# A change to a kernel

A Trainium2 kernel in raw Bass. Each change is traced through the code before it is run; then its result is given, and at the end why.

## The inputs

From the reference program:

~~~python
D_MODEL = 1024
BATCH = 1
SEQ = 1024
DEPTH = 1
DEC_BATCH = 1
DEC_SEQ = 256
PAST_LEN = 128
F32 = jnp.float32
HEAD_DIM = 64
MIX_WIDTH = D_MODEL
N_HEADS_A = MIX_WIDTH // (2 * HEAD_DIM)
WIDTH_A = N_HEADS_A * HEAD_DIM
N_HEADS_B = MIX_WIDTH // (2 * HEAD_DIM)
N_KV_B = N_HEADS_B // 4
WIDTH_B = N_HEADS_B * HEAD_DIM
KV_WIDTH_B = N_KV_B * HEAD_DIM
IN_COLS = 3 * WIDTH_A + WIDTH_B + 2 * KV_WIDTH_B
SPLITS = (WIDTH_A, 2 * WIDTH_A, 3 * WIDTH_A, 3 * WIDTH_A + WIDTH_B, 3 * WIDTH_A + WIDTH_B + KV_WIDTH_B)
DILATED_PATTERNS = ((128, 1), (512, 4), (2048, 16))
ROPE_THETA = 500000.0
ROPE_DIMS_A = HEAD_DIM // 4
AXIAL_THETA = 10000.0
GRID_W = 64
Q_BLOCK = 128
N_GROUPS = 4
EXPERTS_PER_GROUP = 8
N_EXPERTS = N_GROUPS * EXPERTS_PER_GROUP
TOP_K_IN_GROUP = 2
D_EXPERT = D_MODEL // 2
MOE_BLOCK = 128
EPS = 1e-6
NEG = -1e30
kernel_name = 'hybrid_dilated_axial_hmoe_encoder'
_drawn_inputs = setup_inputs
def setup_inputs(seed: int = 0) -> dict:
    key = jax.random.key(seed)
    ks = jax.random.split(key, 26)
    D = D_MODEL
    nrm = jax.random.normal
    return {
        'x_prompt': nrm(ks[0], (BATCH, SEQ, D), F32),
        'x_sample': nrm(ks[1], (DEC_BATCH, DEC_SEQ, D), F32),
        'c_prompt': nrm(ks[2], (BATCH, D), F32),
        'c_sample': nrm(ks[3], (DEC_BATCH, D), F32),
        'ln1_g': 1.0 + 0.05 * nrm(ks[4], (DEPTH, D), F32),
        'ln2_g': 1.0 + 0.05 * nrm(ks[5], (DEPTH, D), F32),
        'w_ada': 0.5 * D ** -0.5 * nrm(ks[6], (DEPTH, D, 6 * D), F32),
        'b_ada': 0.02 * nrm(ks[7], (DEPTH, 6 * D), F32),
        'w_in': D ** -0.5 * nrm(ks[8], (DEPTH, D, IN_COLS), F32),
        'w_out': MIX_WIDTH ** -0.5 * nrm(ks[9], (DEPTH, MIX_WIDTH, D), F32),
        'qn_g': 1.0 + 0.05 * nrm(ks[10], (DEPTH, HEAD_DIM), F32),
        'kn_g': 1.0 + 0.05 * nrm(ks[11], (DEPTH, HEAD_DIM), F32),
        'on_a_g': 1.0 + 0.05 * nrm(ks[12], (DEPTH, WIDTH_A), F32),
        'on_b_g': 1.0 + 0.05 * nrm(ks[13], (DEPTH, WIDTH_B), F32),
        'w_rg': D ** -0.5 * nrm(ks[14], (DEPTH, D, N_GROUPS), F32),
        'b_rg': 0.01 * nrm(ks[15], (DEPTH, N_GROUPS), F32),
        'w_re': D ** -0.5 * nrm(ks[16], (DEPTH, D, N_EXPERTS), F32),
        'b_re': 0.01 * nrm(ks[17], (DEPTH, N_EXPERTS), F32),
        'w1': D ** -0.5 * nrm(ks[18], (DEPTH, N_EXPERTS, D, D_EXPERT), F32),
        'w3': D ** -0.5 * nrm(ks[19], (DEPTH, N_EXPERTS, D, D_EXPERT), F32),
        'w2': D_EXPERT ** -0.5 * nrm(ks[20], (DEPTH, N_EXPERTS, D_EXPERT, D), F32),
        'lnf_g': 1.0 + 0.05 * nrm(ks[21], (D,), F32),
        'w_adaf': 0.5 * D ** -0.5 * nrm(ks[22], (D, 2 * D), F32),
        'b_adaf': 0.02 * nrm(ks[23], (2 * D,), F32),
    }
def setup_inputs(seed=0):
    import zlib
    import numpy as np
    out = dict(_drawn_inputs(seed))
    spreads = {}
    factors = {'ln1_g': 4.974,
     'ln2_g': 3.299,
     'qn_g': 8.0,
     'kn_g': 8.0,
     'on_a_g': 4.43,
     'on_b_g': 4.625,
     'b_rg': 37.895,
     'b_re': 8.0}
    for name, (base, spread) in spreads.items():
        noise = np.random.default_rng([zlib.crc32(name.encode()), seed]).standard_normal(out[name].shape)
        drawn = base * np.exp(spread * noise) if base else spread * noise
        out[name] = jnp.asarray(drawn.astype(out[name].dtype))
    for name, factor in factors.items():
        out[name] = (out[name] * factor).astype(out[name].dtype)
    return out
~~~

## The kernel

This version passes the check below. Parts that the changes do not touch are left out, as marked.

~~~python
from contextlib import ExitStack
import numpy as np
import concourse.bass as bass
from concourse import mybir
F32 = mybir.dt.float32
F32R = mybir.dt.float32r
BF16 = mybir.dt.bfloat16
I32 = mybir.dt.int32
ALU = mybir.AluOpType
ACT = mybir.ActivationFunctionType
AX = mybir.AxisListType
P = 128
D = 1024
KC = D // P
S0, S1 = 1024, 256
T = S0 + S1
# ... lines 17 to 36 left out
class Steps:
    def __init__(self, eng, sem):
        self.eng, self.sem, self.base, self.n = eng, sem, 0, 0
# ... lines 40 to 47 left out
    def leave(self, times):
# ... lines 49 to 61 stand in the diff
        return self.ctx.enter_context(self.nc.psum_tensor(f"{self.prefix}_{name}", list(shape), dt))
    def sem(self, name):
        self.owned.append(self.nc.alloc_semaphore(f"{self.prefix}_{name}"))
        return self.owned[-1]
    def sems(self, name, n):
        return [self.sem(f"{name}{i}") for i in range(n)]
def make_identity(nc, eng, ident, sem):
    eng.memset(ident[:], 0.0).then_inc(sem, 1)
# ... lines 70 to 81 stand in the diff
        pc = m.ps("pc")
# ... lines 83 to 85 left out
        (c_loaded, silued, id_made, cT_ready, cT_copied, ring_used, hi_ready, lo_ready, row_ready,
# ... lines 87 to 93 stand in the diff
            for n in range(NC + NWC):
# ... lines 95 to 100 left out
                w, width = (w_ada, D) if n < NC else (w_in, WHALF)
                sp.dma_start(ring[:, n % NR, 0:width], w.rearrange("(p k) n -> p k n", k=KC)[:, k, v * width:(v + 1) * width]
                             ).then_inc(ring_loaded[n % NR], 16)
                if n == NC + NWC - 6:
                    sp.wait_ge(row_stored, 32)
                    first.load_tiles(sp, x_all, rope_tab, qn_g, kn_g)
                    first.load_mods(sp, mods, 0)
        @block.gpsimd
        def _(pool):
            for v in range(NV):
                pool.dma_start(row[:, v, :], b_ada[v * D:(v + 1) * D].unsqueeze(0).to_broadcast([2, D])).then_inc(bias_loaded[v], 16)
            pool.dma_start(norm_w[:], ln1_g[:].unsqueeze(0).to_broadcast([2, D])).then_inc(norm_w_loaded, 16)
            pool.memset(ident[:], 0.0).then_inc(id_made, 1)
            pool.wait_ge(id_made, 1)
            pool.affine_select(out=ident[:], in_=ident[:], compare_op=ALU.not_equal, fill=1.0, base=0,
                               pattern=[[-1, 2]], channel_multiplier=1).then_inc(id_made, 1)
            pool.wait_ge(row_ready, 1)
            pool.dma_start(mods[:, 0, :], row[:, 0, :]).then_inc(row_stored, 16)
            pool.wait_ge(scaled, 1)
            pool.dma_start(mods[:, 1, :], row[:, 1, :]).then_inc(row_stored, 16)
            pool.wait_ge(row_stored, 32)
        @block.scalar
        def _(act):
            act.wait_ge(c_loaded, 16)
            act.activation(c_sb[:], c_sb[:], ACT.Silu).then_inc(silued, 1)
            for n in range(NWC):
# ... lines 127 to 129 left out
                act.copy(w_hi[:, k, half * WHALF:(half + 1) * WHALF], ring[:, i % NR, :]).then_inc(hi_ready, 1)
        @block.vector
        def _(dve):
            dve.memset(cT[:], 0.0).then_inc(pad_made, 1)
            dve.wait_ge(pad_made, 1)
            dve.wait_ge(cT_ready, 1)
            dve.tensor_copy(cT[:, 0:2 * KC], pc[:, 0:2 * KC]).then_inc(cT_copied, 1)
# ... lines 137 to 144 left out
            for n in range(NWC):
# ... lines 146 to 148 left out
                dve.tensor_tensor(w_lo[:, k, cols], ring[:, (NC + n) % NR, :], w_hi[:, k, cols].bitcast(F32), ALU.subtract).then_inc(lo_ready, 1)
        @block.tensor
        def _(pe):
            pe.wait_ge(silued, 1)
            pe.wait_ge(id_made, 2)
            for k in range(KC):
                mm = pe.transpose(pc[:, 2 * k:2 * k + 2], c_sb[:, k:D:KC], ident[:])
            mm.then_inc(cT_ready, 1)
            pe.wait_ge(cT_copied, 1)
            for n in range(NC):
                v, k = divmod(n, KC)
                pe.wait_ge(ring_loaded[n % NR], 16 * (n // NR + 1))
                for j in range(D // HALF):
                    mm = pe.matmul(pm[v][:, j * HALF:(j + 1) * HALF], cT[:, 2 * k:2 * k + 2], ring[:, n % NR, j * HALF:(j + 1) * HALF],
                                   start=(k == 0), stop=(k == KC - 1))
                mm.then_inc(ring_used, 1)
class First:
    def __init__(self, m):
        self.x, self.rope = m.sb("x", [P, 2, D]), m.sb("rope", [P, 2, 160])
        self.a1, self.sh1, self.gqk = m.sb("a1", [P, D]), m.sb("sh1", [P, D]), m.sb("gqk", [P, 2, HD])
        self.x_loaded, self.rope_loaded = m.sems("x_loaded", 2), m.sems("rope_loaded", 2)
        self.mods_loaded = m.sem("mods_loaded")
    def load_tiles(self, sp, x_all, rope_tab, qn_g, kn_g):
        for t in range(2):
            sp.dma_start(self.x[:, t, :], x_all[t * P:(t + 1) * P, :]).then_inc(self.x_loaded[t], 16)
            sp.dma_start(self.rope[:, t, :], rope_tab[t * P:(t + 1) * P, :]).then_inc(self.rope_loaded[t], 16)
        sp.dma_start(self.gqk[:, 0, :], qn_g[:].unsqueeze(0).to_broadcast([P, HD])).then_inc(self.mods_loaded, 16)
        sp.dma_start(self.gqk[:, 1, :], kn_g[:].unsqueeze(0).to_broadcast([P, HD])).then_inc(self.mods_loaded, 16)
# ... lines 177 to 186 stand in the diff
        hT_hi, hT_lo = m.sb("hT_hi", [P, 2, KC, P], F32R), m.sb("hT_lo", [P, 2, KC, P], F32R)
# ... lines 188 to 190 left out
        ident = m.sb("ident", [P, P])
# ... lines 192 to 198 left out
        (const_made, ss_ready, ms_ready, rstd_ready, h_mul, h_ready, tp_ready, hi_ready, hT_ready, reduced,
# ... lines 200 to 206 stand in the diff
        vectors = [(w_ada, b_ada, v * D, {4: ln2_g}.get(v)) for v in range(2, 6)] + [(w_adaf, b_adaf, 0, None), (w_adaf, b_adaf, D, lnf_g)]
# ... lines 208 to 216 left out
        ring_used, scaled, norm_w_loaded, row_stored = (
            m.sem(n) for n in ("ring_used", "scaled", "norm_w_loaded", "row_stored"))
        moved = m.sb("moved", [2, CW])
        group_added, group_moved = m.sem("group_added"), m.sem("group_moved")
        def tiles(eng, body):
            for t in range(NT):
                body(t, t % 2, t // 2, int(t + 1 >= NT0), t == LAST)
        def order(last):
            return (3, 4, 0, 1, 2) if last else (0, 1, 2, 3, 4)
        stores = [(q_dram, 0, WA), (k_dram, 0, WA), (v_dram, 0, VA), (q_dram, WA, WA)]
        @block.sync
        def _(sp):
            def load_x(t, b):
                sp.dma_start(x[:, b, :], x_all[bass.ts(t, P), :]).then_inc(x_loaded[b], 16)
            def load_rope(t, b):
                sp.dma_start(rope[:, b, :], rope_tab[bass.ts(t, P), :]).then_inc(rope_loaded[b], 16)
# ... lines 233 to 251 left out
            def store_row(i):
# ... lines 253 to 257 left out
                sp.dma_start(mods[:, 2 + v, part * CW:(part + 1) * CW], row[:, i % 2, :]).then_inc(row_stored, 16)
# ... lines 259 to 262 left out
            def body(t, b, u, s_next, last):
# ... lines 264 to 270 left out
                for n in order(last):
# ... lines 272 to 279 left out
                    if n == 4:
                        sp.wait_ge(staged[4], t + 2)
                        sp.dma_start(k_dram[bass.ts(t, P), WA:WA + 128], stage[:, 1536:1664]).then_inc(stored[4], 16)
                        sp.dma_start(v_dram[bass.ts(t, P), VA:VA + 128], stage[:, 1664:1792]).then_inc(stored[4], 16)
# ... lines 284 to 477 left out
class Ahead:
    def __init__(self, m):
        self.raw, self.ident = m.sb("raw", [P, NRAW, D]), m.sb("ident", [P, P])
        self.gain = m.sb("gain", [P, KC])
        self.raw_loaded, self.w_loaded = m.sems("raw_loaded", NRAW), m.sems("w_loaded", KC)
        self.o_loaded, self.x_loaded, self.gain_loaded = m.sems("o_loaded", 2), m.sems("x_loaded", 2), m.sem("gain_loaded")
    def load_weights(self, sp, w_out, on_a_g, on_b_g, x_all):
        half = P // 2
        sp.dma_start(self.gain[0:half, :], on_a_g.rearrange("(p k) -> p k", k=KC)).then_inc(self.gain_loaded, 16)
        sp.dma_start(self.gain[half:P, :], on_b_g.rearrange("(p k) -> p k", k=KC)).then_inc(self.gain_loaded, 16)
        for k in range(KC):
            sp.dma_start(self.raw[:, k, :], w_out.rearrange("(p k) n -> p k n", k=KC)[:, k, :]).then_inc(self.w_loaded[k], 16)
        for t in range(2):
            sp.dma_start(self.raw[:, KC + 2 + t, :], x_all[t * P:(t + 1) * P, :]).then_inc(self.x_loaded[t], 16)
# ... lines 492 to 498 stand in the diff
    PAD = 64
    KW = PAD + S0 + PAD + S1
# ... lines 501 to 507 stand in the diff
        parts_q = m.sb("parts_q", [P, 2, NT, 2, HD], F32R)
        qT, kT, kL = m.sb("qT", [P, 2, T], F32R), m.sb("kT", [P, 2, KW], F32R), m.sb("kL", [P, 2, KW], F32R)
# ... lines 510 to 520 left out
                 "exped", "tp_ready", "pT_kept", "pv_ready", "o_kept")
        (id_made, id_ready, zeros_made, pads_made, zeros_stored, counts_loaded, v_loaded, kv_loaded, qb_loaded, k_hi, q_hi,
# ... lines 523 to 529 stand in the diff
                   (1, "low", 4), (None, "k", NT0), (None, "low", NT0)]
        def turns_at(i):
# ... lines 532 to 535 left out
        def _(sp):
            def load_heads(hp):
                cols = slice(hp * P, (hp + 1) * P)
                sp.dma_start(k[:, :, cols], k_dram[:, cols].rearrange("(t p) n -> p t n", p=P)).then_inc(k_loaded[hp], 16)
                sp.dma_start(q[:, :, cols], q_dram[:, cols].rearrange("(t p) n -> p t n", p=P)).then_inc(q_loaded[hp], 16)
            load_heads(0)
            sp.dma_start(counts.rearrange("p n w -> p (n w)"), count_tab).then_inc(counts_loaded, 16)
            va = v_dram[:, 0:VA]
# ... lines 544 to 558 left out
            for h in range(NHA):
                b = h % 2
                if h == 2:
                    sp.wait_ge(k_lo, 2)
                    sp.dma_start(k[:, :, 0:P], k_dram[:, WA:WA + P].rearrange("(t p) n -> p t n", p=P)).then_inc(kv_loaded, 16)
                    sp.wait_ge(q_lo, 2)
                    sp.dma_start(q[:, :, 0:P], v_dram[:, VA:VA + P].rearrange("(t p) n -> p t n", p=P)).then_inc(kv_loaded, 16)
                if h == 4:
                    sp.wait_ge(q_lo, 4)
                    sp.dma_start(q[:, 0:4, P:2 * P], q_dram[0:P, WA:2 * WA].rearrange("p (t n) -> p t n", n=P)).then_inc(qb_loaded, 16)
# ... lines 569 to 578 left out
        def _(pool):
# ... lines 580 to 591 left out
            for kv in range(NKVB):
                pool.wait_ge(b_hi, 2 * kv + 1)
                pool.tensor_tensor(parts_k[:, kv, :, 2, :], k[:, :, kv * HD:(kv + 1) * HD], parts_k[:, kv, :, 0, :].bitcast(F32), ALU.subtract
                                   ).then_inc(b_lo, 1)
                if kv == 0:
                    pool.wait_ge(b_hi, 2)
                    pool.tensor_tensor(parts_b[:, :, 1, :].rearrange("p (t a) d -> p t a d", a=2), q[:, 0:4, P:2 * P].rearrange("p t (a d) -> p t a d", d=HD),
                                       parts_b[:, :, 0, :].rearrange("p (t a) d -> p t a d", a=2).bitcast(F32), ALU.subtract).then_inc(b_lo, 1)
# ... lines 600 to 605 left out
        def _(act):
# ... lines 607 to 616 left out
            def split_hi_b(kv):
                act.wait_ge(kv_loaded, 32)
                act.wait_ge(turned, NGR * (NHA - 1 + kv))
# ... lines 620 to 622 left out
                if kv == 0:
                    act.wait_ge(qb_loaded, 16)
                    act.copy(parts_b[:, :, 0, :].rearrange("p (t a) d -> p t a d", a=2), q[:, 0:4, P:2 * P].rearrange("p t (a d) -> p t a d", d=HD)).then_inc(b_hi, 1)
# ... lines 626 to 629 left out
            def keep_turned(h, i):
# ... lines 631 to 639 left out
                if what == 0:
                    act.copy(kT[:, h % 2, c:c + w * P], gp[n % 2][:, 0:w * P]).then_inc(turn_kept, 1)
                else:
                    act.copy(kL[:, h % 2, c:c + w * P], gp[n % 2][:, 0:w * P]).then_inc(turn_kept, 1)
            def keep_turned_b(i):
                n = NGR * NHA + i
                kv, what, t0 = TURNS_B[i]
                act.wait_ge(turned, n + 1)
                if what == "q":
                    act.copy(qT_b[:].rearrange("p h t -> p (h t)"), gp[n % 2][:]).then_inc(turn_kept, 1)
# ... lines 650 to 653 left out
                else:
                    act.copy(dst[:, kv, t0 * P:(t0 + 4) * P], gp[n % 2][:]).then_inc(turn_kept, 1)
            def exp(n):
# ... lines 657 to 689 left out
        def _(dve):
            dve.wait_ge(id_made, 2)
            dve.tensor_copy(ident[:], ident_f[:]).then_inc(id_ready, 1)
            dve.tensor_tensor(fold[:], ident_f[:, 0:HD], ident_f[:, HD:P], ALU.add).then_inc(id_ready, 1)
# ... lines 694 to 736 left out
        def _(pe):
# ... lines 738 to 752 left out
            def turn_b(i):
                n = NGR * NHA + i
                kv, what, t0 = TURNS_B[i]
                pe.wait_ge(b_lo, 2 if what == "q" else 1 if kv == 0 else 3)
# ... lines 757 to 818 left out
            for n in range(LAST):
# ... lines 820 to 828 left out
                        turn_b(j)
# ... lines 830 to 836 stand in the diff
    MAIN = [tile < NT0 for tile in TILES]
    UNITS = [(t, kv) for t in range(NT) for kv in range(NKVB)]
# ... lines 839 to 845 left out
        return sum(MAIN[:t])
# ... lines 847 to 853 stand in the diff
        p_hi, p_lo = m.sb("p_hi", [P, 2, NT0, G, P], F32R), m.sb("p_lo", [P, 2, NT0, G, P], F32R)
# ... lines 855 to 868 left out
         o_ready, gapped, weighted, summed, rsum_ready, merged, lowest) = (m.sem(n) for n in names)
# ... lines 870 to 876 stand in the diff
                SHARED.append((n, "fold", u - 2))
            SHARED += [(n, "q", w) for w in range(1, NU) if FIRST_OF[w] - 3 == n]
        SHARED += [(LAST, "fold", NU - 2), (LAST + 1, "fold", NU - 1)]
# ... lines 880 to 888 left out
        def _(sp):
            def load_q(t):
                sp.dma_start(q[:, t % 2, :], q_dram[TILES[t] * P:(TILES[t] + 1) * P, WA:2 * WA]).then_inc(q_loaded[t % 2], 16)
# ... lines 892 to 900 left out
            for t in range(NT):
# ... lines 902 to 911 left out
                sp.dma_start(o_dram[TILES[t] * P:(TILES[t] + 1) * P, 0:WA], o[:, t % 2, 0, :]).then_inc(joined[t % 2], 16)
# ... lines 913 to 916 left out
                sp.dma_start(o_dram[TILES[t] * P:(TILES[t] + 1) * P, WA:2 * WA], o[:, t % 2, 1, :]).then_inc(stored[t % 2], 16)
# ... lines 918 to 967 left out
        def _(act):
            def exp(n):
# ... lines 970 to 999 left out
            def keep_oT(u):
                act.wait_ge(pv_ready, u + 1)
                if u >= 2:
                    act.wait_ge(used, TURN["fold", u - 2] + 1)
# ... lines 1004 to 1018 left out
        def _(dve):
# ... lines 1020 to 1043 left out
            def take_o(u):
                t, kv = UNITS[u]
# ... lines 1046 to 1110 left out
        def _(pe):
            def scores(n):
                u, hh = STEPS[n]
                t, kv = UNITS[u]
# ... lines 1115 to 1138 left out
            def values(u, part, of):
                n_ch, c0 = chunks(u)
                kv = UNITS[u][1]
# ... lines 1142 to 1154 left out
            def use(kind, u):
# ... lines 1156 to 1166 left out
                else:
                    t, kv = UNITS[u]
                    if t and kv == 0:
                        pe.wait_ge(q_lo, t)
                    for j in range(G):
                        mm = pe.transpose(gp[:, j * P:(j + 1) * P].bitcast(F32R),
                                          parts[t % 2][:, kv * G + j].rearrange("p a d -> p (a d)"), ident[:])
# ... lines 1174 to 1187 left out
                        values(u - 1, hh, G)
# ... lines 1189 to 1199 stand in the diff
        wraw, o, x = ring[:, 0:KC, :], ring[:, KC:KC + 2, :], ring[:, KC + 2:KC + 4, :]
# ... lines 1201 to 1203 left out
        h2 = m.sb("h2", [P, D])
# ... lines 1205 to 1213 left out
        (consts, w_consts, hi_ready, lo_ready, mods_loaded, tp_ready, oT_hi_ready, oT_ready, gated, x1_ready, ss_ready,
         ms_ready, rstd_ready, h2_mul, h2_ready, tp2_ready, h2T_ready, logits_ready, logits_kept, carried,
# ... lines 1216 to 1222 stand in the diff
            with eng.Fori(0, LOOPS) as i:
# ... lines 1224 to 1230 left out
        def _(sp):
            def load(t, b):
                sp.dma_start(o[:, b, :], o_dram[bass.ts(t, P), :]).then_inc(o_loaded[b], 16)
                sp.dma_start(x[:, b, :], x_all[bass.ts(t, P), :]).then_inc(x_loaded[b], 16)
            def load_mods(s):
                for dst, v in ((g1, 2), (sh2, 3), (a2, 4)):
                    sp.dma_start(dst[:], mods[s, v, :].unsqueeze(0).to_broadcast([P, D])).then_inc(mods_loaded, 16)
            sp.dma_start(w_r[:, :, 0:NG], w_rg.rearrange("(p k) n -> p k n", k=KC)).then_inc(w_consts, 16)
            sp.dma_start(w_r[:, :, NG:NL], w_re.rearrange("(p k) n -> p k n", k=KC)).then_inc(w_consts, 16)
            sp.dma_start(b_r[:, 0:NG], b_rg.unsqueeze(0).to_broadcast([P, NG])).then_inc(w_consts, 16)
            sp.dma_start(b_r[:, NG:NL], b_re.unsqueeze(0).to_broadcast([P, NE])).then_inc(w_consts, 16)
            load_mods(0)
            def body(t, b, u, s):
# ... lines 1244 to 1248 left out
                sp.dma_start(h2_dram[bass.ts(t, P), :], h2[:]).then_inc(h2_stored, 16)
# ... lines 1250 to 1272 left out
        def _(act):
            act.wait_ge(gain_loaded, 32)
            act.sem_inc(h2_stored, 16)
            def weights_hi(i):
                c, k = divmod(i, KC)
                cols = slice(c * HALF, (c + 1) * HALF)
                act.wait_ge(raw_loaded[k], 16)
                act.activation(w_hi[:, k, cols], wraw[:, k, cols], ACT.Copy, scale=gain[:, k:k + 1]).then_inc(hi_ready, 1)
# ... lines 1281 to 1294 left out
            def body(t, b, u, s):
# ... lines 1296 to 1301 left out
                act.activation(sq[:], x1[:, bass.ts(t, D)], ACT.Square, scale=D ** -0.5, accum_out=ss[:]).then_inc(ss_ready, 1)
# ... lines 1303 to 1305 left out
        def _(dve):
            dve.sem_inc(logits_kept, 1)
            def weights_lo(i):
# ... lines 1309 to 1311 left out
                dve.scalar_tensor_tensor(out=w_lo[:, k, cols], in0=wraw[:, k, cols], scalar=gain[:, k:k + 1],
                                         in1=w_hi[:, k, cols].bitcast(F32), op0=ALU.mult, op1=ALU.subtract).then_inc(lo_ready, 1)
# ... lines 1314 to 1327 left out
            def body(t, b, u, s):
# ... lines 1329 to 1338 left out
                dve.tensor_tensor(x1[:, bass.ts(t, D)], x1[:, bass.ts(t, D)], x[:, b, :], ALU.add).then_inc(x1_ready, 1)
# ... lines 1340 to 1347 left out
                dve.tensor_tensor(h2[:], h2[:], sh2[:], ALU.add).then_inc(h2_ready, 1)
# ... lines 1349 to 1351 left out
        def _(pe):
# ... lines 1353 to 1373 left out
            def body(t, b, u, s):
                pe.wait_ge(oT_ready, t + 1)
                for c in range(2):
                    if not isinstance(t, int) or t:
                        pe.wait_ge(gated, 2 * t - 1 + c)
                    for k in range(KC):
# ... lines 1380 to 1383 left out
                        for a, w in ((oT_hi, w_hi), (oT_hi, w_lo), (oT_lo, w_hi)):
                            mm = pe.matmul(yp[c][:], a[:, b, k, :], w[:, k, c * HALF:(c + 1) * HALF],
                                           start=(k == 0 and w is w_hi and a is oT_hi), stop=(k == KC - 1 and a is oT_lo))
# ... lines 1387 to 1392 left out
                    pe.wait_ge(w_consts, 64)
# ... lines 1394 to 1405 stand in the diff
        upper, ones = m.sb("upper", [P, P], BF16), m.sb("ones", [P, P], BF16)
# ... lines 1407 to 1412 left out
        v1, v2, v3 = (m.sb(n, [P, NT]) for n in ("v1", "v2", "v3"))
# ... lines 1414 to 1419 left out
        before = m.sb("before", [P, NT + 1, NE], BF16)
# ... lines 1421 to 1427 left out
        tp = m.ps("tp")
# ... lines 1429 to 1435 stand in the diff
            steps.did(pool.iota(rev4[:], [[-1, NG]], base=NG, channel_multiplier=0, allow_small_or_imprecise_dtypes=True))
# ... lines 1437 to 1451 left out
        def _(sp):
            for n in range(NEXTRA):
                w, k = (w2[0], FE // P) if n < NEXTRA // 2 else (w3[1], KC)
                rows = slice(n, n + 1) if n < NEXTRA // 2 else slice(2 * n - NEXTRA, 2 * n - NEXTRA + 2)
                sp.dma_start(extra[:, n, :], w.rearrange("(p k) n -> p k n", k=k)[:, rows, :].rearrange("p k n -> p (k n)")
                             ).then_inc(extra_loaded[n], 16)
        @block.scalar
        def _(act):
# ... lines 1460 to 1462 left out
            act.activation(v2[:], v2[:], ACT.Exp).then_inc(e_ready, 1)
        @block.vector
        def _(dve):
# ... lines 1466 to 1487 left out
            dve.tensor_tensor(v2[:], top[:, 1], top[:, 0], ALU.subtract).then_inc(d_ready, 1)
# ... lines 1489 to 1550 left out
            do(dve.tensor_copy(overflow[:], ov[0:1, :]))
            dve.wait_ge(tokens_ready, 1)
            dve.tensor_copy(tokens[:], tp[:, 0:NBLK])
        @block.tensor
        def _(pe):
# ... lines 1556 to 1560 left out
            for n in range(NCH * NT):
                if n % NT == 0:
# ... lines 1563 to 1573 stand in the diff
        xT_hi, xT_lo = m.sb("xT_hi", [P, 2, KC, P], F32R), m.sb("xT_lo", [P, 2, KC, P], F32R)
# ... lines 1575 to 1577 left out
        ident = m.sb("ident", [P, P])
        pa, pb, thp = m.ps("pa"), m.ps("pb"), m.ps("thp")
        py, txp = m.ps("py", (P, D)), m.ps("txp", (P, D))
        names = ("id_made", "rows_ready", "carried", "hi_done", "lo_done", "used", "tx_ready", "xT_hi_ready", "xT_ready",
                 "silued", "hm_ready", "th_ready", "hT_hi_ready", "hT_ready", "y_kept", "y_stored")
# ... lines 1583 to 1589 stand in the diff
                body(e, e % 2, e // 2)
# ... lines 1591 to 1597 left out
        def first(e):
# ... lines 1599 to 1644 left out
        def _(pool):
            make_identity(nc, pool, ident, id_made)
            def gather(e, b):
                pool.tensor_copy(rows[:, b:b + 1], tokens[:, bass.ds(e, 1)]).then_inc(rows_ready, 1)
# ... lines 1649 to 1661 left out
        def _(act):
            act.sem_inc(y_stored, 16)
            def split_hi(e, c):
# ... lines 1665 to 1670 left out
                act.copy(w_hi[:, to, :], src).then_inc(hi_done, 1)
# ... lines 1672 to 1682 left out
            def keep_y(e):
# ... lines 1684 to 1688 left out
                act.dma_start(y_dram[bass.ts(e, P), :], y[:]).then_inc(y_stored, 16)
# ... lines 1690 to 1713 left out
        def _(dve):
            def split_lo(e, c):
                to, _ = place(e, c, NSPL)
                dve.wait_ge(hi_done, number(e, c) + 1)
                dve.tensor_tensor(w_lo[:, to, :], raw_at(e, c)[0], w_hi[:, to, :].bitcast(F32), ALU.subtract).then_inc(lo_done, 1)
# ... lines 1719 to 1752 left out
        def _(pe):
# ... lines 1754 to 1788 left out
            def body(e, b, turn):
                pe.wait_ge(xT_ready, e + 1)
                if not first(e):
                    pe.wait_ge(silued, e)
                for c in chunks(e):
                    if c == 4:
                        before_down(e)
                    if c == 8 and not first(e):
# ... lines 1797 to 1801 left out
                    if c == 1 and not first(e):
# ... lines 1803 to 1805 left out
            def tail():
                th(NE - 1)
                before_down(NE)
# ... lines 1809 to 1818 stand in the diff
        u, hm, hT, y = m.sb("u", [P, FE]), m.sb("hm", [P, FE]), m.sb("hT", [P, FC, P]), m.sb("y", [P, D])
        ident = m.sb("ident", [P, P])
        pa, pb, thp = m.ps("pa"), m.ps("pb"), m.ps("thp")
        py, txp = m.ps("py", (P, D)), m.ps("txp", (P, D))
        names = ("id_made", "w_loaded", "rows_ready", "x_loaded", "tx_ready", "xT_ready", "ab_ready", "silued", "hm_ready",
# ... lines 1824 to 1830 stand in the diff
                with eng.Fori(0, NOV) as j:
# ... lines 1832 to 1834 left out
        def _(sp):
            sp.sem_inc(y_stored, 16)
            def body(j):
                sp.wait_ge(y_stored, 16 * (j + 1))
                sp.sem_inc(carried, 1)
                e = sp.value_load(overflow[0:1, bass.ds(j, 1)], min_val=0, max_val=NE - 1)
                for dst, w, k in ((w1_sb, w1, KC), (w3_sb, w3, KC), (w2_sb, w2, FC)):
# ... lines 1842 to 1845 left out
                sp.dma_start(y_dram[bass.ts(NE + j, P), :], y[:]).then_inc(y_stored, 16)
# ... lines 1847 to 1850 left out
        def _(pool):
            make_identity(nc, pool, ident, id_made)
            def body(j):
                pool.wait_ge(y_stored, 16 * (j + 1))
                pool.sem_inc(carried, 1)
                pool.tensor_copy(rows[:], tokens[:, bass.ds(NE + j, 1)]).then_inc(rows_ready, 1)
# ... lines 1857 to 1881 left out
        def _(pe):
            pe.wait_ge(id_made, 2)
            def body(j):
                pe.wait_ge(x_loaded, 16 * (j + 1))
                for k in range(KC):
                    mm = pe.transpose(txp[:, k * P:(k + 1) * P], xg[:, k:D:KC], ident[:])
# ... lines 1888 to 1895 left out
                for k in range(FC):
                    mm = pe.transpose(thp[:, k * P:(k + 1) * P], hm[:, k:FE:FC], ident[:])
                mm.then_inc(th_ready, 1)
                pe.wait_ge(hT_ready, j + 1)
                for half in range(2):
                    for k in range(FC):
                        mm = pe.matmul(py[:, half * HALF:(half + 1) * HALF], hT[:, k, :],
# ... lines 1903 to 1912 stand in the diff
        ms, rstd, neghalf = m.sb("ms", [P, 2]), m.sb("rstd", [P, 2]), m.sb("neghalf", [P, 1])
        rows = m.sb("rows", [P, NT, 2], I32)
        ident, gate = m.sb("ident", [P, P]), m.sb("gate", [P, NT, 2, P])
        mix = [m.ps(f"mix{i}", (P, D)) for i in range(NM)]
        names = ("eps_made", "id_made", "rows_ready", "gate_ready", "mixed", "gated", "x2_ready", "ms_ready", "rstd_ready", "scaled", "res_ready")
# ... lines 1918 to 1924 stand in the diff
        def _(sp):
            def load_mods(s, which):
                for dst, v in which:
                    sp.dma_start(dst[:, s, :], mods[s, v, :].unsqueeze(0).to_broadcast([P, D])).then_inc(
# ... lines 1929 to 1942 left out
        def _(pool):
            pool.tensor_copy(rows[:].rearrange("p t i -> p i t"), slots[:]).then_inc(rows_ready, 1)
# ... lines 1945 to 1979 left out
        def _(dve):
            dve.memset(ys[:, :, D:D + 1], (EPS * D) ** 0.5).then_inc(eps_made, 1)
            def sum_rows(t):
# ... lines 1983 to 1990 left out
                dve.tensor_tensor(v, v, x1[:, t * D:(t + 1) * D], ALU.add).then_inc(x2_ready, 1)
# ... lines 1992 to 2016 left out
def hybrid_encoder_kernel(nc, x_all, c_all, ln1_g, ln2_g, w_ada, b_ada, w_in, w_out, qn_g, kn_g, on_a_g, on_b_g,
                          w_rg, b_rg, w_re, b_re, w1, w3, w2, lnf_g, w_adaf, b_adaf, rope_tab, count_tab, out):
    def scratch(name, shape):
        return nc.dram_tensor(name, shape, F32, kind="Internal").ap()
    mods = scratch("mods", (2, 8, D))
    q, k, v = scratch("q", (T, WA + NHB * HD)), scratch("k", (T, NKH * HD)), scratch("v", (T, VA + NKVB * HD))
# ... lines 2023 to 2060 stand in the diff
        ang = (pos.astype(np.float32)[:, None] * inv[None, :]).astype(np.float64)
        return np.cos(ang), np.sin(ang)
# ... lines 2063 to 2070 left out
def count_table():
    def counted(delta, patterns, valid=True):
        times = sum(((delta % dil == 0) & (np.abs(delta) <= reach)).astype(np.float64) for dil, reach in patterns) * valid
# ... lines 2074 to 2080 left out
_LAYER = ("ln1_g", "ln2_g", "w_ada", "b_ada", "w_in", "w_out", "qn_g", "kn_g", "on_a_g", "on_b_g", "w_rg", "b_rg", "w_re",
# ... lines 2082 to 2103 left out
~~~

## The check

Each version is built for the chip and then run in the instruction-level simulator with its race detector on. The run must end, and the outputs must be finite and agree with the reference within bounds. A version can fail by a data race, a semaphore race, a deadlock, NaN or inf, wrong values, a read of memory that it has not written, or a refusal by the build. The simulator fills memory that was never written with NaN and refuses most reads of bytes that still belong to an earlier tile.

## Change 1, to the kernel above

~~~diff
--- before.py
+++ after.py
@@ -49,13 +49,18 @@
         assert self.n == self.per, (self.n, self.per)
         self.base, self.n = self.kept + times * self.per, 0
 class Memory:
-    def __init__(self, nc, ctx, prefix):
-        self.nc, self.ctx, self.prefix, self.owned = nc, ctx, prefix, []
+    def __init__(self, nc, ctx, prefix, retired):
+        self.nc, self.ctx, self.prefix, self.owned, self.retired = nc, ctx, prefix, [], retired
         ctx.callback(self.release)
     def release(self):
-        if self.owned:
-            self.nc.clear_and_free_semaphores(self.owned)
-            self.nc.all_engine_barrier()
+        self.retired.extend(self.owned)
+    def block(self):
+        self.clear_retired()
+        return self.ctx.enter_context(self.nc.Block())
+    def clear_retired(self):
+        if self.retired:
+            self.nc.clear_and_free_semaphores(self.retired)
+            self.retired.clear()
     def sb(self, name, shape, dt=F32):
         return self.ctx.enter_context(self.nc.sbuf_tensor(f"{self.prefix}_{name}", shape, dt))
     def ps(self, name, shape=(P, 512), dt=F32):
@@ -70,12 +75,12 @@
     eng.wait_ge(sem, 1)
     eng.affine_select(out=ident[:], in_=ident[:], compare_op=ALU.not_equal, fill=1.0, base=0,
                       pattern=[[-1, P]], channel_multiplier=1).then_inc(sem, 1)
-def stage_modulation(nc, w_hi, w_lo, cT, first, x_all, c_all, w_ada, b_ada, ln1_g, w_in, rope_tab, qn_g, kn_g, mods):
+def stage_modulation(nc, retired, w_hi, w_lo, cT, first, x_all, c_all, w_ada, b_ada, ln1_g, w_in, rope_tab, qn_g, kn_g, mods):
     NR = 10
     WHALF = IN_COLS // 2
     NV, NC, NWC = 2, 2 * KC, 2 * KC
     with ExitStack() as ctx:
-        m = Memory(nc, ctx, "mod")
+        m = Memory(nc, ctx, "mod", retired)
         ring = m.sb("ring", [P, NR, WHALF])
         c_sb, norm_w, row = first.sh1[0:2, :], first.a1[0:2, :], first.x[0:2]
         ident = m.sb("ident", [2, 2])
@@ -87,7 +92,7 @@
          scaled, norm_w_loaded, row_stored, pad_made) = (m.sem(n) for n in names)
         ring_loaded = m.sems("ring_loaded", NR)
         bias_loaded = m.sems("bias_loaded", 2)
-        block = ctx.enter_context(nc.Block())
+        block = m.block()
         @block.sync
         def _(sp):
             sp.dma_start(c_sb[:], c_all).then_inc(c_loaded, 16)
@@ -177,10 +182,10 @@
     def load_mods(self, sp, mods, s):
         sp.dma_start(self.sh1[:], mods[s, 0, :].unsqueeze(0).to_broadcast([P, D])).then_inc(self.mods_loaded, 16)
         sp.dma_start(self.a1[:], mods[s, 1, :].unsqueeze(0).to_broadcast([P, D])).then_inc(self.mods_loaded, 16)
-def stage_projection(nc, w_hi, w_lo, cT, first, x_all, mods, rope_tab, w_ada, b_ada, w_adaf, b_adaf, ln2_g, lnf_g, q_dram, k_dram, v_dram):
+def stage_projection(nc, retired, w_hi, w_lo, cT, first, x_all, mods, rope_tab, w_ada, b_ada, w_adaf, b_adaf, ln2_g, lnf_g, q_dram, k_dram, v_dram):
     CW, KS, NR = 256, 4, 2
     with ExitStack() as ctx:
-        m = Memory(nc, ctx, "prj")
+        m = Memory(nc, ctx, "prj", retired)
         x, rope, a1, sh1, gqk = first.x, first.rope, first.a1, first.sh1, first.gqk
         x_loaded, rope_loaded, mods_loaded = first.x_loaded, first.rope_loaded, first.mods_loaded
         h = m.sb("h", [P, D])
@@ -200,7 +205,7 @@
          ms8_ready, rs8_ready, dve_own) = (m.sem(n) for n in names)
         proj_ready, copied, squared = m.sems("proj_ready", 5), m.sems("copied", 5), m.sems("squared", 5)
         staged, stored = m.sems("staged", 5), m.sems("stored", 5)
-        block = ctx.enter_context(nc.Block())
+        block = m.block()
         bank_read = copied[:3] + squared[3:]
         LAST = NT - 1
         PLACE = (slice(0, 512), slice(512, 1024), None, slice(1024, 1536), slice(1536, 1792))
@@ -492,7 +497,7 @@
     def load_o(self, sp, o_dram):
         for t in range(2):
             sp.dma_start(self.raw[:, KC + t, :], o_dram[t * P:(t + 1) * P, :]).then_inc(self.o_loaded[t], 16)
-def stage_dilated(nc, ahead, kT_b, kL_b, v2_b, parts_b, qT_b, ident_f, ident, fold, q_dram, k_dram, v_dram, count_tab, branches, y_dram):
+def stage_dilated(nc, retired, ahead, kT_b, kL_b, v2_b, parts_b, qT_b, ident_f, ident, fold, q_dram, k_dram, v_dram, count_tab, branches, y_dram):
     near_dram, far_dram = branches
     HP, STEPS = NHA // 2, NT0 + 1
     LAST = NHA * STEPS
@@ -501,7 +506,7 @@
     SAMPLE = PAD + S0 + PAD
     NGR = STEPS
     with ExitStack() as ctx:
-        m = Memory(nc, ctx, "dil")
+        m = Memory(nc, ctx, "dil", retired)
         rows = ahead.raw[:].rearrange("p s d -> p (s d)")
         q, k = (rows[:, i * NT * WA:(i + 1) * NT * WA].rearrange("p (t n) -> p t n", n=WA) for i in range(2))
         parts_k = m.sb("parts_k", [P, 2, NT, 4, HD], F32R)
@@ -523,7 +528,7 @@
          k_lo, q_lo, b_hi, b_lo, turned, turn_kept, scores_ready, masked, exped, tp_ready, pT_kept, pv_ready, o_kept
          ) = (m.sem(n) for n in names)
         q_loaded, k_loaded, stored = m.sems("q_loaded", HP), m.sems("k_loaded", HP), m.sems("stored", 2)
-        block = ctx.enter_context(nc.Block())
+        block = m.block()
         def turns(i):
             return i // 3, 4 * (i % 3), min(4, NT - 4 * (i % 3))
         TURNS_B = [(0, "k", 0), (0, "k", 4), (0, "low", 0), (0, "low", 4), (0, "q", 0), (1, "k", 0), (1, "k", 4), (1, "low", 0),
@@ -830,7 +835,7 @@
                 if n:
                     values(n - 1)
             values(LAST - 1)
-def stage_grouped(nc, ahead, w_out, on_a_g, on_b_g, x_all, kT, kL, v2, parts0, qT0, ident_f, ident, fold, q_dram, branches, o_dram):
+def stage_grouped(nc, retired, ahead, w_out, on_a_g, on_b_g, x_all, kT, kL, v2, parts0, qT0, ident_f, ident, fold, q_dram, branches, o_dram):
     near_dram, far_dram = branches
     G = NHB // NKVB
     TILES = (0, 1, 2, NT0, 3, 4, NT0 + 1, 5, 6, 7)
@@ -847,7 +852,7 @@
     def branch_loads(t):
         return sum(32 if MAIN[i] else 16 for i in range(t % 2, t + 1, 2))
     with ExitStack() as ctx:
-        m = Memory(nc, ctx, "gqa")
+        m = Memory(nc, ctx, "gqa", retired)
         q = m.sb("q", [P, 2, WA])
         parts, qT = (parts0, m.sb("parts", [P, NHB, 2, HD], F32R)), (qT0, m.sb("qT", [P, G, P], F32R))
         s, prob = m.sb("s", [P, 2, S0]), m.sb("prob", [P, 2, S0])
@@ -870,7 +875,7 @@
         tp_ready, hi_kept, lo_kept = m.sems("tp_ready", 2), m.sems("hi_kept", 2), m.sems("lo_kept", 2)
         q_loaded, stored, joined, parts_loaded = (m.sems("q_loaded", 2), m.sems("stored", 2), m.sems("joined", 2),
                                                   m.sems("parts_loaded", 2))
-        block = ctx.enter_context(nc.Block())
+        block = m.block()
         SHARED = []
         for n, (u, hh) in enumerate(STEPS):
             if hh in (2, None) and u >= 2:
@@ -1189,11 +1194,11 @@
             use("fold", NU - 2)
             values(NU - 1, 0, 1)
             use("fold", NU - 1)
-def stage_output(nc, ahead, w1, w3, logits, o_dram, x_all, mods, w_rg, b_rg, w_re, b_re,
+def stage_output(nc, retired, ahead, w1, w3, logits, o_dram, x_all, mods, w_rg, b_rg, w_re, b_re,
                  x1, h2_dram):
     NL = NG + NE
     with ExitStack() as ctx:
-        m = Memory(nc, ctx, "out")
+        m = Memory(nc, ctx, "out", retired)
         w_hi, w_lo = m.sb("w_hi", [P, KC, D], F32R), m.sb("w_lo", [P, KC, D], F32R)
         ring, ring_loaded, gain, ident = ahead.raw, ahead.raw_loaded, ahead.gain, ahead.ident
         raw_loaded, o_loaded, x_loaded, gain_loaded = ahead.w_loaded, ahead.o_loaded, ahead.x_loaded, ahead.gain_loaded
@@ -1216,7 +1221,7 @@
          h2_stored
          ) = (m.sem(n) for n in names)
         yp_ready = m.sems("yp_ready", 2)
-        block = ctx.enter_context(nc.Block())
+        block = m.block()
         LOOPS = 3
         def tiles(eng, body):
             body(0, 0, 0, 0)
@@ -1394,12 +1399,12 @@
             tiles(pe, body)
             turn_h2(NT - 1)
             router(NT - 1)
-def stage_route(nc, extra, extra_loaded, w2, w3, logits, gates, slots, tokens, overflow):
+def stage_route(nc, retired, extra, extra_loaded, w2, w3, logits, gates, slots, tokens, overflow):
     NCH, CONSTS = 2, 12
     NB2 = NBLK + NBLK % 2
     THR = T // P - 1
     with ExitStack() as ctx:
-        m = Memory(nc, ctx, "rt")
+        m = Memory(nc, ctx, "rt", retired)
         rev4, rev8 = m.sb("rev4", [P, NG]), m.sb("rev8", [P, EPG])
         iota_e, iota_b, thr = m.sb("iota_e", [P, NE]), m.sb("iota_b", [P, NOV]), m.sb("thr", [P, THR])
         tok = m.sb("tok", [P, NT])
@@ -1429,7 +1434,7 @@
         own_sem, consts, subbed, exped, d_ready, e_ready, sel_ready, pos_ready, places_ready, tokens_ready = (
             m.sem(n) for n in ("own", "consts", "subbed", "exped", "d_ready", "e_ready", "sel_ready", "pos_ready",
                                "places_ready", "tokens_ready"))
-        block = ctx.enter_context(nc.Block())
+        block = m.block()
         @block.gpsimd
         def _(pool):
             steps = Steps(pool, consts)
@@ -1563,11 +1568,11 @@
                     pe.wait_ge(places_ready, n // NT + 1)
                 mm = pe.matmul(tp[:, 0:NB2], at_place[:, n, :], in_blk[:, n, :], start=(n == 0), stop=(n == NCH * NT - 1))
             mm.then_inc(tokens_ready, 1)
-def stage_experts(nc, raw, raw_loaded, extra, extra_loaded, tokens, h2_dram, w1, w3, w2, y_dram):
+def stage_experts(nc, retired, raw, raw_loaded, extra, extra_loaded, tokens, h2_dram, w1, w3, w2, y_dram):
     FC = FE // P
     CH, NSPL = D, 6
     with ExitStack() as ctx:
-        m = Memory(nc, ctx, "exp")
+        m = Memory(nc, ctx, "exp", retired)
         w_hi, w_lo = m.sb("w_hi", [P, NSPL, CH], F32R), m.sb("w_lo", [P, NSPL, CH], F32R)
         rows = m.sb("rows", [P, 2], I32)
         xg = m.sb("xg", [P, 2, D])
@@ -1583,7 +1588,7 @@
         (id_made, rows_ready, carried, hi_done, lo_done, used, tx_ready, xT_hi_ready, xT_ready,
          silued, hm_ready, th_ready, hT_hi_ready, hT_ready, y_kept, y_stored) = (m.sem(n) for n in names)
         x_loaded = m.sems("x_loaded", 2)
-        block = ctx.enter_context(nc.Block())
+        block = m.block()
         LOOPS = (NE - 6) // 2
         def experts(eng, body, tail=None):
             for e in range(4):
@@ -1809,10 +1814,10 @@
                 for c in chunks(NE):
                     down(NE, c)
             experts(pe, body, tail)
-def stage_overflow(nc, tokens, overflow, h2_dram, w1, w3, w2, y_dram):
+def stage_overflow(nc, retired, tokens, overflow, h2_dram, w1, w3, w2, y_dram):
     FC = FE // P
     with ExitStack() as ctx:
-        m = Memory(nc, ctx, "ovf")
+        m = Memory(nc, ctx, "ovf", retired)
         w1_sb, w3_sb, w2_sb = m.sb("w1", [P, KC, FE]), m.sb("w3", [P, KC, FE]), m.sb("w2", [P, FC, D])
         rows = m.sb("rows", [P, 1], I32)
         xg, xT = m.sb("xg", [P, D]), m.sb("xT", [P, KC, P])
@@ -1824,7 +1829,7 @@
                  "th_ready", "hT_ready", "y_ready", "y_kept", "y_stored", "carried")
         (id_made, w_loaded, rows_ready, x_loaded, tx_ready, xT_ready, ab_ready, silued, hm_ready, th_ready, hT_ready, y_ready,
          y_kept, y_stored, carried) = (m.sem(n) for n in names)
-        block = ctx.enter_context(nc.Block())
+        block = m.block()
         def blocks(eng, body):
             number = eng.value_load(overflow[0:1, NOV:NOV + 1], min_val=0, max_val=NOV)
             with eng.If(number > 0):
@@ -1903,10 +1908,10 @@
                                        w2_sb[:, k, half * HALF:(half + 1) * HALF], start=(k == 0), stop=(k == FC - 1))
                 mm.then_inc(y_ready, 1)
             blocks(pe, body)
-def stage_combine(nc, raw, gates, slots, x1, y_dram, mods, out):
+def stage_combine(nc, retired, raw, gates, slots, x1, y_dram, mods, out):
     NY, NM, AHEAD = 3, 3, 4
     with ExitStack() as ctx:
-        m = Memory(nc, ctx, "fin")
+        m = Memory(nc, ctx, "fin", retired)
         g2, shf, af = m.sb("g2", [P, 2, D]), m.sb("shf", [P, 2, D]), m.sb("af", [P, 2, D])
         ya, yb = raw[:, 0:NT, :], m.sb("yb", [P, NT, D])
         ys, sq, res = m.sb("ys", [P, NY, D + 1]), m.sb("sq", [P, D + 1]), m.sb("res", [P, 2, D])
@@ -1918,7 +1923,7 @@
         (eps_made, id_made, rows_ready, gate_ready, mixed, gated, x2_ready, ms_ready, rstd_ready, scaled, res_ready) = (m.sem(n) for n in names)
         y_loaded = m.sems("y_loaded", NT)
         stored, g2_loaded, last_loaded = m.sems("stored", 2), m.sems("g2_loaded", 2), m.sems("last_loaded", 2)
-        block = ctx.enter_context(nc.Block())
+        block = m.block()
         def seq(t):
             return int(t >= NT0)
         @block.sync
@@ -2023,38 +2028,42 @@
     branches = scratch("near", (T, NHA, BW)), scratch("far", (S0, NHA, BW))
     o, h2 = scratch("o", (T, D)), scratch("h2", (T, D))
     y = scratch("y", (NBLK * P, D))
+    retired = []
     with ExitStack() as ctx:
-        m = Memory(nc, ctx, "in")
+        m = Memory(nc, ctx, "in", retired)
         w_hi, w_lo = m.sb("w_hi", [P, KC, IN_COLS], F32R), m.sb("w_lo", [P, KC, IN_COLS], F32R)
         cT, first = m.sb("cT", [P, 2 * KC + 32]), First(m)
-        stage_modulation(nc, w_hi, w_lo, cT, first, x_all, c_all, w_ada, b_ada, ln1_g, w_in, rope_tab, qn_g, kn_g, mods)
-        stage_projection(nc, w_hi, w_lo, cT, first, x_all, mods, rope_tab, w_ada, b_ada, w_adaf, b_adaf, ln2_g, lnf_g, q, k, v)
+        stage_modulation(nc, retired, w_hi, w_lo, cT, first, x_all, c_all, w_ada, b_ada, ln1_g, w_in, rope_tab, qn_g, kn_g, mods)
+        stage_projection(nc, retired, w_hi, w_lo, cT, first, x_all, mods, rope_tab, w_ada, b_ada, w_adaf, b_adaf, ln2_g, lnf_g, q, k, v)
     late = ExitStack()
-    ahead = Ahead(Memory(nc, late, "ahead"))
+    held = Memory(nc, late, "ahead", retired)
+    ahead = Ahead(held)
     with ExitStack() as ctx:
-        m = Memory(nc, ctx, "kv")
+        m = Memory(nc, ctx, "kv", retired)
         kT, kL, v2 = m.sb("kT", [P, NKVB, T], F32R), m.sb("kL", [P, NKVB, T], F32R), m.sb("v2", [P, NT, NKVB, 2, HD], F32R)
         partsB, qTB = m.sb("parts", [P, NHB, 2, HD], F32R), m.sb("qT", [P, NHB // NKVB, P], F32R)
         ident_f, ident, fold = ahead.ident, m.sb("ident", [P, P], F32R), m.sb("fold", [P, HD])
-        stage_dilated(nc, ahead, kT, kL, v2, partsB, qTB, ident_f, ident, fold, q, k, v, count_tab, branches, y)
-        stage_grouped(nc, ahead, w_out, on_a_g, on_b_g, x_all, kT, kL, v2, partsB, qTB, ident_f, ident, fold, q, branches, o)
+        stage_dilated(nc, retired, ahead, kT, kL, v2, partsB, qTB, ident_f, ident, fold, q, k, v, count_tab, branches, y)
+        stage_grouped(nc, retired, ahead, w_out, on_a_g, on_b_g, x_all, kT, kL, v2, partsB, qTB, ident_f, ident, fold, q, branches, o)
     with ExitStack() as ctx:
-        m = Memory(nc, ctx, "route")
+        m = Memory(nc, ctx, "route", retired)
         x1 = m.sb("x1", [P, NT * D])
         logits, gates = m.sb("logits", [P, NT, NG + NE]), m.sb("gates", [P, 2, NT])
         slots, tokens = m.sb("slots", [P, 2, NT], I32), m.sb("tokens", [P, NBLK], I32)
         overflow = m.sb("overflow", [1, NOV + 1], I32)
         with ExitStack() as ring_ctx:
             raw, raw_loaded = ahead.raw, ahead.raw_loaded
-            stage_output(nc, ahead, w1, w3, logits, o, x_all, mods, w_rg, b_rg, w_re, b_re,
+            stage_output(nc, retired, ahead, w1, w3, logits, o, x_all, mods, w_rg, b_rg, w_re, b_re,
                          x1, h2)
-            beside = Memory(nc, ring_ctx, "beside")
+            beside = Memory(nc, ring_ctx, "beside", retired)
             extra, extra_loaded = beside.sb("extra", [P, NEXTRA, D]), beside.sems("extra_loaded", NEXTRA)
-            stage_route(nc, extra, extra_loaded, w2, w3, logits, gates, slots, tokens, overflow)
-            stage_experts(nc, raw, raw_loaded, extra, extra_loaded, tokens, h2, w1, w3, w2, y)
-        stage_overflow(nc, tokens, overflow, h2, w1, w3, w2, y)
-        stage_combine(nc, raw, gates, slots, x1, y, mods, out)
+            stage_route(nc, retired, extra, extra_loaded, w2, w3, logits, gates, slots, tokens, overflow)
+            stage_experts(nc, retired, raw, raw_loaded, extra, extra_loaded, tokens, h2, w1, w3, w2, y)
+        stage_overflow(nc, retired, tokens, overflow, h2, w1, w3, w2, y)
+        stage_combine(nc, retired, raw, gates, slots, x1, y, mods, out)
     late.close()
+    held.clear_retired()
+    nc.all_engine_barrier()
 def rope_table():
     def angles(pos, n, theta):
         inv = (theta ** (-np.arange(0, n, 2, dtype=np.float64) / n)).astype(np.float32)
~~~

### Trace

1. Hunks in order.
- `Memory` takes a shared list `retired`. `release` no longer clears, frees or runs a barrier; it only extends `retired`. New `block()` runs `clear_retired()` and then enters `nc.Block()`.
- All nine stages take `retired`, and `block = ctx.enter_context(nc.Block())` becomes `block = m.block()`.
- The kernel function makes `retired = []`, passes it to the `in`, `ahead`, `kv`, `route` and `beside` memories, keeps `held`, and ends with `held.clear_retired()` and `nc.all_engine_barrier()`.
- No tile shape, PSUM bank, operand, wait or increment inside a stage changes.

2. Order at a stage's end. In each stage's `ExitStack` the `ctx.callback(self.release)` is registered first and the block is entered last, or nearly so. On exit the block closes, tensors are freed, and `release` runs last. Before the change, `clear_and_free_semaphores(self.owned)` came right after the block's exit and `all_engine_barrier()` followed it. After the change, the clear of stage A is emitted after stage B's allocations and before B's block. Nothing is emitted between A's block exit and that clear, so the clear has the same predecessors as before.

3. Does the lost barrier leave SBUF reuse unordered? Stage B reuses A's bytes, for example the `ahead` tiles over `in_w_hi`. In the old code, the clear itself was preceded only by the block's exit, and it had to follow every engine's last wait on those semaphores. The block's exit therefore brings the engines together at least as far as the clearing engine. Whether it also holds back the other engines stands in the builder and is not printed; the name and use of `Block` suggest a full join. This remains a small residual risk.

4. Semaphores that B allocates before its block. `mod` semaphores: at the call of `stage_projection` they sit in `retired`, still allocated. The generators `m.sem(n) for n in names`, `proj_ready`, `copied`, `squared`, `staged` and `stored` therefore receive other numbers. Pool or any other engine may clear the `mod` numbers while the others start projecting, and these semaphores are untouched. Stage C would get the cleared numbers only after B's block exit. For semaphores allocated before `m.block()` the scheme holds.

5. Count. The Trainium skill gives 256 semaphores per NeuronCore in its overview. Now two stages are live together. Projection holds 5 × 5 plus some 25 to 30 named ones; modulation some 25; `First` 2 + 2 + 1 = 5. That is below 100. At `dil`: projection and `First` (about 60), `ahead` (NRAW + 8 + 5) and `dil` (about 35), some 120 to 130. This is under 256; how many the builder keeps for itself is not printed. No overrun is visible.

6. Allocations outside a stage. `Ahead(held)` allocates after projection's exit, when `retired` holds projection's and `First`'s numbers. The free ones are `mod`'s, cleared before projection's block, and that block's exit lies between. `beside.sems("extra_loaded", NEXTRA)` comes after `stage_output`; the free ones were cleared before the output block, whose exit likewise lies between. Both follow the rule of step 4.

7. Is any semaphore allocated after `m.block()` within a stage? In `stage_projection`, `block = m.block()` stands just before `bank_read`. Further down, past `vectors = [...]`, stand
`ring_used, scaled, norm_w_loaded, row_stored = (m.sem(n) for n in (...))`
and
`group_added, group_moved = m.sem("group_added"), m.sem("group_moved")`.
These lines are unchanged and come after the block is entered. By then `clear_retired()` has run `clear_and_free_semaphores(self.retired)` with the `mod` semaphores, so those numbers are back in the free pool.

8. Which numbers can they get? Freed at that moment: `mod`'s `c_loaded` ... `pad_made`, ten `ring_loaded`, two `bias_loaded`. Six requests follow at least (lines 208 to 216 may hold more). An allocator that takes the lowest free number, or the last one freed, hands out `mod` numbers; only one that exhausts never-used numbers first avoids them. The printed lines do not show which.

9. Consequence of reuse, with values. Suppose `row_stored` of projection gets a number that modulation left at 32, say its own `row_stored` (two DMAs of 16). The clear is one engine's instruction at the head of projection, and no `all_engine_barrier()` follows it now. `sp` then issues `sp.dma_start(mods[:, 2 + v, ...]).then_inc(row_stored, 16)`, and whichever engine refills `row` waits on it. No barrier orders the clear on its engine with the increment or wait on another. If nothing else does, a wait for 16 could be met by the stale 32, or the clear could wipe an increment. The same would hold for `ring_used`, `scaled`, `group_added` and `group_moved`. The skill's overview says that engines run in parallel and synchronise only through semaphores, so program position gives no order across them.

10. Could something else order it? The old `self.nc.all_engine_barrier()` directly after the clear did exactly that, and it is gone. The new code has only `self.ctx.enter_context(self.nc.Block())` after the clear; a block's entry that joins all engines would close it, but the printed lines do not show one. If the clearing engine passed a semaphore to each user before its first use there would be an order, but lines 208 to 216 and 284 to 477 are left out.

11. Remaining stages. In `stage_grouped`, `SHARED` after the block is a Python list. In `stage_combine`, `stored`, `g2_loaded` and `last_loaded` come before the block. `stage_overflow`, `stage_dilated` and `stage_output` show no later `m.sem`. At the end, `late.close()` adds `ahead`'s semaphores, `held.clear_retired()` needs only `nc` and the list, and a barrier follows. No name is undefined, and each call passes `retired` second, as each signature expects.

12. Weighing. The design is sound for semaphores made before `m.block()`. Projection's late six break that rule: they can be numbers cleared moments earlier, with no barrier between the clear and their first increment or wait. A race detector that works on order, not timing, would report this on every schedule if the numbers are reused and nothing else orders their increments and waits after the clear. The open points are the allocator's order and what a block's entry does. Forecast: a semaphore race in projection, with a pass as the alternative.

Verdict before the run: it fails with a semaphore race (chance of passing: 35 in 100).

### Result

The version failed with a semaphore race.

~~~text
SemaphoreRace: SP (I-296) increments semaphore 105:prj_ring_loaded0 from 0 to 16 but is not ordered after Pool (I-292), which cleared it: on hardware the increment may land before that and be discarded.
~~~

## Trying a fix

Steps 7 to 9 found this: semaphores requested after projection's `block = m.block()` reuse numbers just cleared. Number 105, `prj_ring_loaded0`, likely comes from left-out lines 208 to 216; SP's increment I-296 lacks order after Pool's clear I-292. Entering the block after `group_moved` keeps the removed barriers out.

~~~diff
--- before.py
+++ after.py
@@ -206,5 +206,4 @@
         proj_ready, copied, squared = m.sems("proj_ready", 5), m.sems("copied", 5), m.sems("squared", 5)
         staged, stored = m.sems("staged", 5), m.sems("stored", 5)
-        block = m.block()
         bank_read = copied[:3] + squared[3:]
         LAST = NT - 1
@@ -224,4 +223,5 @@
         moved = m.sb("moved", [2, CW])
         group_added, group_moved = m.sem("group_added"), m.sem("group_moved")
+        block = m.block()
         def tiles(eng, body):
             for t in range(NT):
~~~

Every projection semaphore is now taken while modulation's numbers are still held, so none can be one that Pool clears at that block's head. The next stages reuse those numbers only after projection's block exit. A few more semaphores are live together, with 256 in all. The remaining risks are a left-out line between the two places that uses `block`, a late request hidden in another stage, and a missing join at a block's exit. Chance of passing: 82 in 100.

The patched version passed the check.

The pass bears out that, with the block entered after `group_moved`, projection's semaphores no longer get the numbers that Pool clears at that block's head; SP's increment of `prj_ring_loaded0` itself is not ordered after the clear, and need not be. The patched version was not run on a chip. The patch cures the fault and adds no barrier. It gives up only a little of the semaphore pool, since the late requests no longer draw on modulation's numbers. The request for `prj_ring_loaded0` is not printed. The pass bears out that it stands in lines 208 to 216, the only left-out lines between the block's old place and its new one. The printed lines show no other place to mend.

## Why change 1 failed

The rule that decides the case is the check's own: an increment of a semaphore that reuses a cleared number must be ordered after the clear of that number. The Trainium skill's overview adds that engines run in parallel and meet only through semaphores. Before the change, `all_engine_barrier()` right after the clear in `release` gave that order to every engine. By the message, a chip could lose the increment too (not run).

The trace in hindsight. Steps 7 to 9 decided it.

Step 2 is false for projection: "emitted after stage B's allocations"; at least six of that stage's semaphores are allocated after the clear, as step 7 found. Step 12's "Projection's late six" is short: the message adds one of `ring_loaded`, from the left-out lines.

The counts 25, 5, ten and two, six and 32 hold when recounted. Step 5's totals are estimates resting partly on left-out lines. Step 9's pair, `row_stored`, was an example; the run reported another semaphore. The result settles steps 8 and 10: the allocator did reuse a cleared number, and block entry did not order it. Step 3's doubt about SBUF reuse was not reported, and the patched version passed.

To carry over. When a semaphore clear is deferred and its barrier dropped, list every semaphore allocated after the clear and before the next point that joins the engines: each may receive a cleared number, and its increments must then be ordered after the clear, and so must any wait that the stale value could meet.
